# A change to a kernel

A Trainium2 kernel in raw Bass. Each change is traced through the code before it is run; then its result is given, and at the end why.

## The inputs

From the reference program:

~~~python
D_MODEL = 1024
BATCH = 1
SEQ = 512
DEPTH = 2
CHUNK = 64
LEFT_CHUNKS = 8
BAND = LEFT_CHUNKS + 1
N_HEADS = 16
HEAD_DIM = D_MODEL // N_HEADS
D_ATT = N_HEADS * HEAD_DIM
REL_CLIP = 128
N_REL = 2 * REL_CLIP + 1
D_RNN = ((4 * D_MODEL // 3 + 127) // 128) * 128
RNN_BLOCKS = 16
RNN_BLOCK_DIM = D_RNN // RNN_BLOCKS
CONV_WIDTH = 4
LRU_C = 8.0
D_FF = ((8 * D_MODEL // 3 + 127) // 128) * 128
EPS = 1e-6
IN_SPLITS = (D_RNN, 2 * D_RNN, 2 * D_RNN + D_ATT, 2 * D_RNN + 2 * D_ATT,
             2 * D_RNN + 3 * D_ATT, 2 * D_RNN + 3 * D_ATT + D_MODEL)
D_IN = 2 * D_RNN + 3 * D_ATT + 2 * D_MODEL
kernel_name = "hybrid_rglru_chunkattn_macaron"
_drawn_inputs = setup_inputs
def setup_inputs(seed: int = 0) -> dict:
    key = jax.random.key(seed)
    ks = jax.random.split(key, 32)
    nrm = lambda k, shape, scale: jax.random.normal(k, shape, jnp.float32) * scale
    gain = lambda k, shape: 1.0 + 0.02 * jax.random.normal(k, shape, jnp.float32)
    u = jax.random.uniform(ks[9], (DEPTH, D_RNN), jnp.float32, minval=0.9, maxval=0.999)
    a0 = u ** (1.0 / LRU_C)
    return {
        "x": nrm(ks[0], (BATCH, SEQ, D_MODEL), 1.0),
        "norm_ffn1": gain(ks[1], (DEPTH, D_MODEL)),
        "ffn1_w_gate": nrm(ks[2], (DEPTH, D_MODEL, D_FF), D_MODEL ** -0.5),
        "ffn1_w_up": nrm(ks[3], (DEPTH, D_MODEL, D_FF), D_MODEL ** -0.5),
        "ffn1_w_down": nrm(ks[4], (DEPTH, D_FF, D_MODEL), D_FF ** -0.5),
        "norm_mix": gain(ks[5], (DEPTH, D_MODEL)),
        "w_in": nrm(ks[6], (DEPTH, D_MODEL, D_IN), D_MODEL ** -0.5),
        "gate_bias": nrm(ks[7], (DEPTH, 2 * D_MODEL), 0.01),
        "conv_w": nrm(ks[8], (DEPTH, CONV_WIDTH, D_RNN), CONV_WIDTH ** -0.5),
        "conv_b": nrm(ks[10], (DEPTH, D_RNN), 0.01),
        "rg_w_a": nrm(ks[11], (DEPTH, RNN_BLOCKS, RNN_BLOCK_DIM, RNN_BLOCK_DIM), RNN_BLOCK_DIM ** -0.5),
        "rg_b_a": nrm(ks[12], (DEPTH, D_RNN), 0.01),
        "rg_w_x": nrm(ks[13], (DEPTH, RNN_BLOCKS, RNN_BLOCK_DIM, RNN_BLOCK_DIM), RNN_BLOCK_DIM ** -0.5),
        "rg_b_x": nrm(ks[14], (DEPTH, D_RNN), 0.01),
        "rg_lambda": jnp.log(a0) - jnp.log1p(-a0),
        "w_up_a": nrm(ks[15], (DEPTH, D_RNN, D_MODEL), D_RNN ** -0.5),
        "q_gain": gain(ks[16], (DEPTH, HEAD_DIM)),
        "k_gain": gain(ks[17], (DEPTH, HEAD_DIM)),
        "rel_table": nrm(ks[18], (DEPTH, N_HEADS, N_REL), 0.1),
        "w_up_b": nrm(ks[19], (DEPTH, D_ATT, D_MODEL), D_ATT ** -0.5),
        "w_out": nrm(ks[20], (DEPTH, D_MODEL, D_MODEL), D_MODEL ** -0.5),
        "norm_ffn2": gain(ks[21], (DEPTH, D_MODEL)),
        "ffn2_w_gate": nrm(ks[22], (DEPTH, D_MODEL, D_FF), D_MODEL ** -0.5),
        "ffn2_w_up": nrm(ks[23], (DEPTH, D_MODEL, D_FF), D_MODEL ** -0.5),
        "ffn2_w_down": nrm(ks[24], (DEPTH, D_FF, D_MODEL), D_FF ** -0.5),
    }
def setup_inputs(seed=0):
    import zlib
    import numpy as np
    out = dict(_drawn_inputs(seed))
    spreads = {}
    factors = {'norm_ffn1': 4.392,
     'norm_mix': 5.79,
     'gate_bias': 8.0,
     'rg_b_a': 23.293,
     'rg_b_x': 8.0,
     'q_gain': 8.0,
     'k_gain': 8.0,
     'rel_table': 7.362,
     'norm_ffn2': 4.984,
     'conv_b': 3.129}
    for name, (base, spread) in spreads.items():
        noise = np.random.default_rng([zlib.crc32(name.encode()), seed]).standard_normal(out[name].shape)
        drawn = base * np.exp(spread * noise) if base else spread * noise
        out[name] = __import__('jax').numpy.asarray(drawn.astype(out[name].dtype))
    for name, factor in factors.items():
        out[name] = (out[name] * factor).astype(out[name].dtype)
    return out
~~~

## The kernel

This version passes the check below. Parts that the changes do not touch are left out, as marked.

~~~python
from contextlib import ExitStack
import numpy as np
import concourse.bass as bass
from concourse import mybir
F32, F32R = mybir.dt.float32, mybir.dt.float32r
ACT, ALU = mybir.ActivationFunctionType, mybir.AluOpType
P = 128
D, S, DEPTH = 1024, 512, 2
HEADS, HD, CHUNK = 16, 64, 64
REL_CLIP, CONV, LRU_C, EPS = 128, 4, 8.0, 1e-6
RNN = ((4 * D // 3 + P - 1) // P) * P
RB = RNN // 16
FF = ((8 * D // 3 + P - 1) // P) * P
KD, KR, KF, KS = D // P, RNN // P, FF // P, S // P
PAIR = 2 * P
TURNS = FF // PAIR
SLOTS, AHEAD = 4, 3
CW = 4 * PAIR
XR0, YR0, Q0 = 0, RNN, 2 * RNN
K0, V0, G0 = Q0 + D, Q0 + 2 * D, Q0 + 3 * D
BANDS = [(m, g, k) for m in range(KR) for g in range(2) for k in (m - 1, m, m + 1) if 0 <= k < KR]
BPC = CW // P
RG_CHUNKS = -(-len(BANDS) // BPC)
G8 = [(0, 4), (4, 8)]
G22 = [(0, 4), (4, 8), (8, 12), (12, 16), (16, 20), (20, 22)]
G11A = [(0, 4), (4, 8), (8, 11)]
G11B = [(0, 3), (3, 6), (6, 9), (9, 11)]
UP_A = [G11A, G11A, G11B, G11B]
XR_CHUNKS = (KR // 2) * len(G8) + 1
FFN_CHUNKS = TURNS * 4 + (KD // 2) * len(G22)
MIX_CHUNKS = 2 * XR_CHUNKS + RG_CHUNKS + sum(map(len, UP_A)) + 2 * KD + 2 * KD + KD + KD + KD
CHUNKS = 2 * FFN_CHUNKS + MIX_CHUNKS
BEFORE_ATTENTION = FFN_CHUNKS + MIX_CHUNKS - 3 * KD
PAR, NPAR = {}, 0
# ... lines 35 to 38 left out
RELW = 2 * REL_CLIP + 1
RELPAD = 3 * P - 1
RELROW = 5 * P
LINE = 512
SMALL_END = 200
TURNED = [(0, KS * P, (0,)), (KS * P, KS * P, (1, 3)), (2 * KS * P, 2 * P, (2,))]
LATE, EARLY = (3, 2), (1, 0)
BANDS_HELD = 3
HALF_LN2 = 0.5 * float(np.log(2.0))
TINY = 1e-37
PER_TURN = {"hi_made": 4, "lo_made": 4, "chunk_begun": 4, "for_dve": 4, "silu_made": 2, "to_split": 2,
            "split_hi": 2, "split_lo": 2,
            **{f"bank_read{b}": 1 for b in range(4)}, **{f"raw_loaded{s}": 16 for s in range(SLOTS)}}
PER_LAYER = {
    "hi_made": CHUNKS, "lo_made": CHUNKS, "chunk_begun": CHUNKS, "for_act": 57, "for_dve": 147,
    "silu_made": 4 * TURNS,
    "square_made": 3 * KD + 2 * KD, "square_used": 3 * KD + 2 * KD, "rstd_made": 3,
    "to_split": 3 * KD + 4 * TURNS + KR + KD, "split_hi": 106, "split_lo": 98,
    "conv_begun": KR, "gated": KR, "tanh_made": KR, "logs_made": KR, "diff_made": KR, "drive_made": KR,
    "conv_step": 2 * KR, "scan_step": 2 * KR, "soft_step": 18, "lam_exp": 1, "decay_made": 1,
    "gelu_made": KR, "qk_made": 2 * KD, "qk_rstd": 2 * KD, "band_masked": 1,
    "scored": HEADS * KS, "exp_made": HEADS * KS, "inv_made": HEADS, "late_prob": HEADS * 2, "early_prob": HEADS * 2,
    "turned0": KD * 3, "turned1": KD * 3, "heads_out": KD, "gb_made": KD, "gb_act": KD,
    "bank_read0": 47, "bank_read1": 46, "bank_read2": 55, "bank_read3": 55,
    "bank_read4": 48, "bank_read5": 46, "bank_read6": 27, "bank_read7": 27,
    **{f"raw_loaded{s}": 16 * CHUNKS // SLOTS for s in range(SLOTS)},
    **{f"band_loaded{n}": 32 * len(range(n, HEADS, BANDS_HELD)) for n in range(BANDS_HELD)}, "par_loaded": 16}
class Count:
    def __init__(self, start):
        self.n, self.loops = start, {}
# ... lines 69 to 74 left out
    def __init__(self, sems, starts):
        self.names = {id(s): n for n, s in sems.items()}
        self.all = {n: Count(starts.get(n, 0)) for n in sems}
        self.open = {}
    def step(self, sem, by=1):
        self.all[self.names[id(sem)]].n += by
    def made(self, sem, by=1):
        self.step(sem, by)
        return by
    def now(self, sem, back=0):
        self.step(sem, -back)
        v = self.all[self.names[id(sem)]].value()
        self.step(sem, back)
        return v
    def next(self, sem, by=1):
        self.step(sem, by)
        return self.now(sem)
    def enter(self, kind, table, reg, first=0):
        self.open[kind] = (table, first, {n: c.n for n, c in self.all.items()})
        for n, c in self.all.items():
            c.loops[kind] = (reg, table.get(n, 0))
            c.n -= first * table.get(n, 0)
    def leave(self, kind, passes):
        table, first, before = self.open.pop(kind)
        for n, c in self.all.items():
            per = table.get(n, 0)
            made = c.n + first * per - before[n]
            assert made in (0, per), (kind, n, made, per)
            c.n = before[n] + made * (passes - first)
            del c.loops[kind]
def trunk(nc, x_in, w_gate1, w_up1, w_down1, w_in, rg_band, w_up_a, w_up_b, w_out, w_gate2, w_up2, w_down2,
          params, rel_rev, first_gain, out):
    rel_rows = nc.dram_tensor("rel_rows", (DEPTH * HEADS, RELROW), F32)
    rel_band = nc.dram_tensor("rel_band", (DEPTH * HEADS, P, S), F32)
    ctx = ExitStack()
    with ctx:
        def sb(name, shape, dt=F32):
            return ctx.enter_context(nc.sbuf_tensor(name, shape, dt))
        def sem(name):
            return ctx.enter_context(nc.semaphore(name))
        line_up = sb("line_up", [P, (LINE - (16384 + 4 * 32) % LINE) % LINE // 4])
        ident, ones, ones_head = sb("ident", [P, P]), sb("ones", [P, P]), sb("ones_head", [P, P])
# ... lines 117 to 122 left out
        next_gain = sb("next_gain", [P, KD])
        line_up_wide = sb("line_up_wide", [P, SMALL_END])
        x = sb("x", [P, KD, S])
        h_hi, h_lo = sb("h_hi", [P, KD, S], F32R), sb("h_lo", [P, KD, S], F32R)
        raw = sb("raw", [P, SLOTS, CW])
        whi, wlo = sb("whi", [P, SLOTS, CW], F32R), sb("wlo", [P, SLOTS, CW], F32R)
        tmp = sb("tmp", [P, 2, S])
        square = sb("square", [P, 2, S])
        rstd = square[:, 0, :]
        def views(*parts):
            made = []
            with ExitStack() as scope:
                for n, (name, shape, dt) in enumerate(parts):
                    made.append(scope.enter_context(nc.sbuf_tensor(name, shape, dt)))
            return made
        R = KR * S
        act_hi, act_lo, gate, _ = views(("act_hi", [P, KF, S], F32R), ("act_lo", [P, KF, S], F32R),
                                        ("gate", [P, 2, S], F32), ("pad_f", [P, 2048 - 8], F32))
        u, u_hi, u_lo, r = views(("u", [P, KR, S], F32), ("u_hi", [P, KR, S], F32R), ("u_lo", [P, KR, S], F32R),
                                 ("r", [P, KR, S], F32))
        _, scan, y = views(("pad_a", [P, R], F32), ("scan", [P, KR, S], F32), ("y", [P, KR, S], F32))
        ya_hi, _, ya_lo = views(("ya_hi", [P, KR, S], F32R), ("pad_b", [P, 2 * R], F32), ("ya_lo", [P, KR, S], F32R))
        TRI, N = P * (KS * (KS + 1) // 2), KD * S
# ... lines 146 to 149 left out
        o_hi, o_lo = views(("o_hi", [P, KD, S], F32R), ("o_lo", [P, KD, S], F32R))
        _, m_hi, m_lo = views(("pad_h", [P, 4 * N], F32), ("m_hi", [P, KD, S], F32R), ("m_lo", [P, KD, S], F32R))
        x_tok, rel_t = views(("x_tok", [P, KS, D], F32), ("rel_t", [DEPTH * HEADS, RELROW], F32))
        y_tok, = views(("y_tok", [P, KS, D], F32))
        prob = [p0, p1]
        qk = [q, k]
        pt = [[pt0[:, at:at + width] for at, width, _ in TURNED],
              [square[:, 0, :], square[:, 1, :], pt1_tail[:, :]]]
        bias_of = [tmp[:, 0, :], tmp[:, 1, :], band2[:, :]]
        ps = ctx.enter_context(nc.psum_tensor("ps", [P, 8, S], F32))
        hi_made, lo_made, chunk_begun = sem("hi_made"), sem("lo_made"), sem("chunk_begun")
        raw_loaded = [sem(f"raw_loaded{s}") for s in range(SLOTS)]
        for_act, for_dve = sem("for_act"), sem("for_dve")
        bank_read = [sem(f"bank_read{b}") for b in range(8)]
        silu_made = sem("silu_made")
        square_made, square_used, rstd_made = sem("square_made"), sem("square_used"), sem("rstd_made")
        to_split, split_hi, split_lo = sem("to_split"), sem("split_hi"), sem("split_lo")
        conv_begun, conv_step, gated, tanh_made = sem("conv_begun"), sem("conv_step"), sem("gated"), sem("tanh_made")
        logs_made, diff_made, drive_made = sem("logs_made"), sem("diff_made"), sem("drive_made")
        scan_step, soft_step = sem("scan_step"), sem("soft_step")
        lam_exp, decay_made = sem("lam_exp"), sem("decay_made")
        gelu_made, qk_made, qk_rstd = sem("gelu_made"), sem("qk_made"), sem("qk_rstd")
        scored, exp_made, inv_made = sem("scored"), sem("exp_made"), sem("inv_made")
        late_prob, early_prob = sem("late_prob"), sem("early_prob")
        turned, heads_out = [sem(f"turned{e}") for e in range(2)], sem("heads_out")
        gb_made, gb_act = sem("gb_made"), sem("gb_act")
        band_masked = sem("band_masked")
        band_loaded = [sem(f"band_loaded{n}") for n in range(BANDS_HELD)]
        par_loaded = sem("par_loaded")
# ... lines 179 to 196 left out
        rel_loaded, rel_padded, rel_stored, consts_made = (
            sem("rel_loaded"), sem("rel_padded"), sem("rel_stored"), sem("consts_made"))
        out_made, out_stored = [sem(f"out_made{h}") for h in range(2)], sem("out_stored")
        STARTS = {"lo_made": SLOTS}
        def counts(**starts):
            return Counts(counted, {**STARTS, **starts})
        def mix_bank(n):
            return 2 + n % 6
        XR_T, RG_T, YR_T, G_T, UA_T, QK_T = np.cumsum([0, KR, 2 * KR, KR, KD, KD]).tolist()
        V_BANKS = [2, 3, 4, 5, 6, 7, 4, 5]
        UB_T, OUT_T = 0, KD
        def score_bank(e, i):
            return 2 * e + i % 2
        TURN_BANK, OUT_BANK, GB_BANK = (4, 5), 6, 7
        block = ctx.enter_context(nc.Block())
        @block.sync
        def _(sp):
            C = counts(lo_made=0)
            place = [0]
            def load(src, shape):
                s = place[0] % SLOTS
                place[0] += 1
                sp.wait_ge(lo_made, C.next(lo_made))
                n = int(np.prod(shape))
                dst = raw[:, s, 0:n].rearrange("p (a b) -> p a b", a=shape[0]) if len(shape) == 2 else raw[:, s, 0:n]
                sp.dma_start(dst, src).then_inc(raw_loaded[s], 16)
            def rows(w, kt):
                return w.rearrange("l (k p) n -> p (l k) n", p=P)
            def pairs(w, kt, l, col, n_pairs, groups):
                v_ = rows(w, kt)
                for j in range(n_pairs):
                    for a, b in (groups[j] if isinstance(groups[0], list) else groups):
                        load(v_[:, bass.ds(l * kt + a, b - a), col + j * PAIR:col + (j + 1) * PAIR], (b - a, PAIR))
            def ffn(w_gate, w_up, w_down, l):
                g_, u_ = rows(w_gate, KD), rows(w_up, KD)
                with sp.Fori(0, TURNS) as i:
                    C.enter("turn", PER_TURN, i)
                    for w in (g_, u_):
                        for a, b in G8:
                            load(w[:, bass.ds(l * KD + a, 4), bass.ds(i * PAIR, PAIR)], (4, PAIR))
                    C.leave("turn", TURNS)
                pairs(w_down, KF, l, 0, KD // 2, G22)
            x_t = x_in.rearrange("b (t p) d -> p (b t) d", p=P)
            for n in range(KS):
                sp.dma_start(x_tok[:, n, :], x_t[:, n, :]).then_inc(x_loaded[n], 16)
            sp.dma_start(next_gain[:, :], first_gain).then_inc(gain_loaded, 16)
            sp.dma_start(rel_t[:, RELPAD:RELPAD + RELW], rel_rev).then_inc(rel_loaded, 16)
            with sp.Fori(0, DEPTH) as l:
                C.enter("layer", PER_LAYER, l)
                sp.wait_ge(par_free, l + 1)
                sp.dma_start(par[:, :].rearrange("p (a n) -> p a n", a=1),
                             params.rearrange("l p n -> p l n")[:, bass.ds(l, 1), :]).then_inc(par_loaded, 16)
                ffn(w_gate1, w_up1, w_down1, l)
                win = rows(w_in, KD)
# ... lines 251 to 289 left out
                        load(up_b[:, bass.ds(l * KD + a, b - a), j * PAIR:(j + 1) * PAIR], (b - a, PAIR))
                pairs(w_out, KD, l, 0, KD // 2, G8)
                ffn(w_gate2, w_up2, w_down2, l)
                C.leave("layer", DEPTH)
            for _ in range(AHEAD):
                load(rows(w_up_b, KD)[:, 0:4, 0:PAIR], (4, PAIR))
            out_t = out.rearrange("b (t p) d -> p (b t) d", p=P)
            for t in range(KS):
                for half in range(2):
                    sp.wait_ge(out_made[half], t + 1)
                    at = slice(half * S, (half + 1) * S)
                    sp.dma_start(out_t[:, t, at], y_tok[:, t, at]).then_inc(out_stored, 16)
            sp.wait_ge(out_stored, 2 * KS * 16)
        @block.gpsimd
        def _(pool):
            C = counts()
            nc.gpsimd.memset(soft[:, 0, :], 0.0).then_inc(chunk_begun, AHEAD)
            nc.gpsimd.memset(soft[:, 1, :], 0.0).then_inc(square_used, 2)
            nc.gpsimd.memset(soft[:, 2, :], 0.0).then_inc(par_free, 1)
            nc.gpsimd.memset(ident[:, :], 0.0).then_inc(consts_made, 1)
            nc.gpsimd.memset(ones[:, :], 1.0).then_inc(lo_made, SLOTS)
            nc.gpsimd.memset(ones_head[:, :], 0.0).then_inc(consts_made, 1)
            pool.wait_ge(consts_made, 2)
            nc.gpsimd.affine_select(out=ident[:, :], in_=ident[:, :], compare_op=ALU.not_equal, fill=1.0, base=0,
                                    pattern=[[-1, P]], channel_multiplier=1).then_inc(consts_made, 1)
            nc.gpsimd.memset(ones_head[0:HD, 0:HD], 1.0).then_inc(consts_made, 1)
            pool.wait_ge(consts_made, 4)
            nc.gpsimd.memset(ones_head[HD:P, HD:P], 1.0).then_inc(consts_made, 1)
            pool.wait_ge(consts_made, 5)
            def lo(c, s):
                pool.wait_ge(hi_made, c + 1)
                nc.gpsimd.tensor_tensor(wlo[:, s, :], raw[:, s, :], whi[:, s, :].bitcast(F32), ALU.subtract
                                        ).then_inc(lo_made, 1)
            for c in range(AHEAD):
                lo(c, c)
            with pool.Fori(0, DEPTH) as l:
                C.enter("layer", PER_LAYER, l)
                with pool.Fori(0, BEFORE_ATTENTION // SLOTS - 1) as n:
                    for s in range(SLOTS):
                        lo(l * CHUNKS + n * SLOTS + (AHEAD + s), (AHEAD + s) % SLOTS)
                def ring(c):
                    lo(l * CHUNKS + BEFORE_ATTENTION + c, (BEFORE_ATTENTION + c) % SLOTS)
                ring(-1)
                ring(0)
                ring(1)
                ring(2)
                for t in range(KD):
                    ring(AHEAD + t)
                with pool.Fori(0, (CHUNKS - BEFORE_ATTENTION - KD) // SLOTS) as n:
                    for s in range(SLOTS):
                        lo(l * CHUNKS + n * SLOTS + (BEFORE_ATTENTION + KD + AHEAD + s), (AHEAD + s) % SLOTS)
                C.leave("layer", DEPTH)
        @block.scalar
        def _(act):
            C = counts()
            place = [0]
            def ring(n=1):
                for _ in range(n):
                    s = place[0] % SLOTS
                    place[0] += 1
                    act.wait_ge(chunk_begun, C.next(chunk_begun))
                    act.wait_ge(raw_loaded[s], C.next(raw_loaded[s], 16))
                    nc.scalar.activation(whi[:, s, :], raw[:, s, :], ACT.Copy).then_inc(hi_made, C.made(hi_made))
            def col(name, j=0):
                return par[:, PAR[name] + j:PAR[name] + j + 1]
            def read(b, dst, func, **how):
                act.wait_ge(for_act, C.next(for_act))
                nc.scalar.activation(dst, ps[:, b, :], func, **how).then_inc(bank_read[b], C.made(bank_read[b]))
            def hi_of(dst, src):
                act.wait_ge(to_split, C.next(to_split))
                nc.scalar.activation(dst, src, ACT.Copy).then_inc(split_hi, C.made(split_hi))
            def squared(t, src):
                act.wait_ge(square_used, C.next(square_used))
                nc.scalar.activation(square[:, t % 2, :], src, ACT.Square).then_inc(square_made, C.made(square_made))
            def summed(ahead):
                C.step(square_used, ahead)
                act.wait_ge(square_used, C.now(square_used))
                C.step(square_used, -ahead)
            def rstd_from(b):
                act.preload_act_table_set("natural_log_exp_and_others")
                summed(2)
                nc.scalar.activation(rstd, ps[:, b, :], ACT.Ln, scale=1.0 / D, bias=EPS
                                     ).then_inc(bank_read[b], C.made(bank_read[b]))
                act.wait_ge(bank_read[b], C.now(bank_read[b]))
                nc.scalar.activation(rstd, rstd, ACT.Exp, scale=-0.5).then_inc(rstd_made, C.made(rstd_made))
            def renewed(t, b, to_ffn):
                C.step(bank_read[b])
                if to_ffn:
                    hi_of(h_hi[:, t, :], tmp[:, t % 2, :])
                else:
                    act.wait_ge(bank_read[b], C.now(bank_read[b]))
                if to_ffn or t < KD - 2:
                    squared(t, x[:, t, :])
                else:
                    C.step(square_used)
                    nc.scalar.activation(tmp[:, t % 2, :], x[:, t, :], ACT.Square
                                         ).then_inc(square_made, C.made(square_made))
            def ffn(to_ffn):
                with act.Fori(0, TURNS) as i:
                    C.enter("turn", PER_TURN, i)
                    ring(2)
                    for m in range(2):
                        C.step(bank_read[m])
                        act.wait_ge(bank_read[m], C.now(bank_read[m]))
                        nc.scalar.activation(gate[:, m, :], gate[:, m, :], ACT.Silu
                                             ).then_inc(silu_made, C.made(silu_made))
                    ring(2)
                    for m in range(2):
                        C.step(bank_read[2 + m])
                        hi_of(act_hi[:, :, :].rearrange("p k s -> p (k s)")[:, bass.ds((i * 2 + m) * S, S)],
                              tmp[:, m, :])
                    C.leave("turn", TURNS)
                for j in range(KD // 2):
                    ring(len(G22))
                    for t in (2 * j, 2 * j + 1):
                        renewed(t, 4 + t % 4, to_ffn)
            for t in range(KD + 1):
                if t < KD:
                    act.wait_ge(for_act, C.next(for_act))
                    nc.scalar.activation(x[:, t, :], ps[:, t, :], ACT.Copy
                                         ).then_inc(bank_read[t], C.made(bank_read[t]))
# ... lines 411 to 418 left out
            act.wait_ge(rel_stored, 16)
            act.dma_start(rel_band[:, :, :], bass.AP(rel_rows, P - 1, [[RELROW, DEPTH * HEADS], [-1, P], [1, S]])
                          ).then_inc(rel_stored, 16)
            with act.Fori(0, DEPTH) as l:
                C.enter("layer", PER_LAYER, l)
                C.step(par_loaded, 16)
                rstd_from(4)
                C.step(soft_step, 2)
                act.wait_ge(soft_step, C.now(soft_step))
                nc.scalar.activation(soft[:, 1, :], soft[:, 1, :], ACT.Exp, scale=-1.0
                                     ).then_inc(lam_exp, C.made(lam_exp))
                C.step(soft_step, 16)
                ffn(False)
# ... lines 432 to 440 left out
                def conv_hi(t):
                    act.wait_ge(bank_read[mix_bank(XR_T + t)], C.now(bank_read[mix_bank(XR_T + t)]))
                    nc.scalar.activation(u_hi[:, t, :], u[:, t, :], ACT.Copy).then_inc(split_hi, C.made(split_hi))
# ... lines 444 to 577 left out
                        ring(2)
                    renewed(t, mix_bank(OUT_T + t), True)
                rstd_from(4)
                ffn(True)
                C.leave("layer", DEPTH)
            for t in range(KS):
                act.wait_ge(for_act, C.next(for_act))
                nc.scalar.activation(y_tok[:, t, 0:S], ps[:, 2 * t, :], ACT.Copy).then_inc(out_made[0], 1)
        @block.vector
        def _(dve):
            C = counts(square_used=2)
            def col(name, j=0):
                return par[:, PAR[name] + j:PAR[name] + j + 1]
            def lo_of(dst, src, hi):
                dve.wait_ge(split_hi, C.next(split_hi))
                nc.vector.tensor_tensor(dst, src, hi.bitcast(F32), ALU.subtract).then_inc(split_lo, C.made(split_lo))
            def added(t):
                dve.wait_ge(square_made, C.next(square_made, 2 if t == 1 else 1))
# ... lines 596 to 605 left out
            def renewed(t, gain, first=False):
                if t >= 2 or not first:
                    dve.wait_ge(split_lo, C.now(split_lo))
                nc.vector.tensor_scalar(tmp[:, t % 2, :], x[:, t, :], gain, None, ALU.mult
                                        ).then_inc(to_split, C.made(to_split))
                if t >= 1:
                    lo_of(h_lo[:, t - 1, :], tmp[:, (t - 1) % 2, :], h_hi[:, t - 1, :])
                if t >= 2:
                    added(t - 1)
                if t == KD - 1:
                    lo_of(h_lo[:, t, :], tmp[:, t % 2, :], h_hi[:, t, :])
                    C.step(square_made)
                    C.step(square_used, 2)
            def norm(name):
                C.step(bank_read[0])
                dve.wait_ge(rstd_made, C.next(rstd_made))
                def scaled(t):
                    nc.vector.scalar_tensor_tensor(tmp[:, t % 2, :], x[:, t, :], col(name, t), rstd, ALU.mult,
                                                   ALU.mult).then_inc(to_split, C.made(to_split))
                scaled(0)
                scaled(1)
                for t in range(KD):
                    lo_of(h_lo[:, t, :], tmp[:, t % 2, :], h_hi[:, t, :])
                    if t + 2 < KD:
                        dve.wait_ge(split_lo, C.now(split_lo))
                        scaled(t + 2)
            def ffn(to_ffn):
                with dve.Fori(0, TURNS) as i:
                    C.enter("turn", PER_TURN, i)
                    for m in range(2):
                        dve.wait_ge(for_dve, C.next(for_dve))
                        nc.vector.tensor_tensor(gate[:, m, :], ps[:, m, :], rstd, ALU.mult
                                                ).then_inc(bank_read[m], C.made(bank_read[m]))
                    for m in range(2):
                        dve.wait_ge(split_lo, C.now(split_lo, 1 - m))
                        dve.wait_ge(for_dve, C.next(for_dve))
                        nc.vector.tensor_tensor(tmp[:, m, :], ps[:, 2 + m, :], rstd, ALU.mult
                                                ).then_inc(bank_read[2 + m], C.made(bank_read[2 + m]))
                    for m in range(2):
                        dve.wait_ge(silu_made, C.next(silu_made))
                        dve.wait_ge(bank_read[2 + m], C.now(bank_read[2 + m]))
                        nc.vector.tensor_tensor(tmp[:, m, :], tmp[:, m, :], gate[:, m, :], ALU.mult
                                                ).then_inc(to_split, C.made(to_split))
                    for m in range(2):
                        at = bass.ds((i * 2 + m) * S, S)
                        lo_of(act_lo[:, :, :].rearrange("p k s -> p (k s)")[:, at], tmp[:, m, :],
                              act_hi[:, :, :].rearrange("p k s -> p (k s)")[:, at])
                    C.leave("turn", TURNS)
                for t in range(KD):
                    dve.wait_ge(for_dve, C.next(for_dve))
                    nc.vector.scalar_tensor_tensor(x[:, t, :], ps[:, 4 + t % 4, :], 0.5, x[:, t, :], ALU.mult, ALU.add
                                                   ).then_inc(bank_read[4 + t % 4], C.made(bank_read[4 + t % 4]))
                    if to_ffn:
                        dve.wait_ge(bank_read[4 + t % 4], C.now(bank_read[4 + t % 4]))
                        renewed(t, next_gain[:, t:t + 1])
                    else:
                        squares_behind(t)
# ... lines 663 to 668 left out
                C.step(bank_read[t])
                dve.wait_ge(bank_read[t], C.now(bank_read[t]))
                renewed(t, next_gain[:, t:t + 1], True)
            with dve.Fori(0, DEPTH) as l:
                C.enter("layer", PER_LAYER, l)
                dve.wait_ge(par_loaded, C.next(par_loaded, 16))
                lam = par[:, PAR["lam"]:PAR["lam"] + KR]
                neg, z, c, e = (soft[:, n, :] for n in range(4))
                nc.vector.tensor_scalar(neg, lam, -1.0, None, ALU.mult).then_inc(soft_step, C.made(soft_step))
                dve.wait_ge(soft_step, C.now(soft_step))
                nc.vector.tensor_tensor(z, neg, lam, ALU.max).then_inc(soft_step, C.made(soft_step))
                C.step(bank_read[4])
                dve.wait_ge(rstd_made, C.next(rstd_made))
# ... lines 682 to 734 left out
                def yr_out(t):
                    dve.wait_ge(for_dve, C.next(for_dve))
                    nc.vector.tensor_copy(y[:, t, :], ps[:, mix_bank(YR_T + t), :]
                                      ).then_inc(bank_read[mix_bank(YR_T + t)], C.made(bank_read[mix_bank(YR_T + t)]))
# ... lines 739 to 882 left out
                C.step(bank_read[4])
                dve.wait_ge(rstd_made, C.next(rstd_made))
                nc.vector.tensor_copy(next_gain[:, :], par[:, PAR["ffn1_next"]:PAR["ffn1_next"] + KD]
                                      ).then_inc(par_free, 1)
                ffn(True)
                C.leave("layer", DEPTH)
            for t in range(KS):
                dve.wait_ge(for_dve, C.next(for_dve))
                nc.vector.tensor_copy(y_tok[:, t, S:D], ps[:, 2 * t + 1, :]).then_inc(out_made[1], 1)
        @block.tensor
        def _(pe):
            C = counts(square_used=2)
# ... lines 895 to 909 left out
            def columns(s, at, m):
                return whi[:, s, at + m * P:at + (m + 1) * P], wlo[:, s, at + m * P:at + (m + 1) * P]
            def pair(groups, kt, banks, hi, lo, ready, wait, behind=None):
                for g, (a, z) in enumerate(groups):
                    s = chunk()
                    for m, b in enumerate(banks):
                        if g == 0:
                            pe.wait_ge(bank_read[b], C.now(bank_read[b]))
                        for kk in range(a, z):
                            if wait and m == 0:
                                pe.wait_ge(split_lo, C.next(split_lo))
                            ins = product(b, *columns(s, (kk - a) * PAIR, m), hi[:, kk, :], lo[:, kk, :],
                                          kk == 0, kk == kt - 1)
                        if g == len(groups) - 1:
                            ins.then_inc(ready, C.made(ready))
                            C.step(bank_read[b])
                    if behind:
                        behind(g)
# ... lines 928 to 934 left out
            def summed(b, parts):
                last = len(parts) - 1
                C.step(square_made, KD - last)
                pe.wait_ge(square_used, C.next(square_used, KD - last - 1))
                pe.wait_ge(bank_read[b], C.now(bank_read[b]))
                for n, part in enumerate(parts):
                    if n:
                        pe.wait_ge(square_made, C.next(square_made))
                    pe.matmul(ps[:, b, :], ones[:, :], part, start=n == 0, stop=n == last
                              ).then_inc(square_used, C.made(square_used))
                C.step(bank_read[b])
            def ffn():
                pair(G8, KD, (0, 1), h_hi, h_lo, for_dve, True,
                     lambda g: g == 0 and summed(4, [square[:, 0, :], square[:, 1, :]]))
                pair(G8, KD, (2, 3), h_hi, h_lo, for_dve, False)
                with pe.Fori(1, TURNS) as i:
                    C.enter("turn", PER_TURN, i, 1)
                    pair(G8, KD, (0, 1), h_hi, h_lo, for_dve, False)
                    pair(G8, KD, (2, 3), h_hi, h_lo, for_dve, False)
                    C.leave("turn", TURNS)
                for j in range(KD // 2):
                    pair(G22, KF, (4 + 2 * (j % 2), 5 + 2 * (j % 2)), act_hi, act_lo, for_dve, j == 0)
            pe.wait_ge(consts_made, 5)
            for n in range(KS):
                pe.wait_ge(x_loaded[n], 16)
                for t in range(KD):
                    ins = pe.transpose(ps[:, t, n * P:(n + 1) * P], x_tok[:, n, t * P:(t + 1) * P], ident[:, :])
                    if n == KS - 1:
                        ins.then_inc(for_act, C.made(for_act))
                        C.step(bank_read[t])
            with pe.Fori(0, DEPTH) as l:
                C.enter("layer", PER_LAYER, l)
                ffn()
                summed(0, [square[:, 1, :], tmp[:, 0, :], tmp[:, 1, :]])
                for t in range(0, KR - 1, 2):
# ... lines 970 to 1106 left out
                for m in range(2):
                    b = mix_bank(UB_T + m)
                    for kk in range(*G8[1]):
                        ins = product(b, *columns(s, (kk - G8[1][0]) * PAIR, m), o_hi[:, kk, :], o_lo[:, kk, :],
                                      False, kk == KD - 1)
                    ins.then_inc(for_dve, C.made(for_dve))
                    C.step(bank_read[b])
                for t in range(2, KD, 2):
                    pair(G8, KD, (mix_bank(UB_T + t), mix_bank(UB_T + t + 1)), o_hi, o_lo, for_dve, False)
                for t in range(0, KD, 2):
                    pair(G8, KD, (mix_bank(OUT_T + t), mix_bank(OUT_T + t + 1)), m_hi, m_lo, for_dve, t == 0)
                ffn()
                C.leave("layer", DEPTH)
            for b in range(1, 8):
                pe.wait_ge(bank_read[b], C.now(bank_read[b]))
            for t in range(KS):
                for half in range(2):
                    for n in range(KD // 2):
                        ins = pe.transpose(ps[:, 2 * t + half, n * P:(n + 1) * P],
                                           x[:, half * (KD // 2) + n, t * P:(t + 1) * P], ident[:, :])
                    ins.then_inc(for_dve if half else for_act, C.made(for_dve if half else for_act))
def tri(i):
    return P * (i * (i + 1) // 2)
def kernel(**inputs):
    import concourse.bacc as bacc
    from concourse.bass_utils import run_bass_kernel_spmd as run
    a = {n: np.ascontiguousarray(v) for n, v in inputs.items()}
    def tiles(v):
        return v.reshape(DEPTH, -1, P).transpose(0, 2, 1)
    conv = a["conv_w"].reshape(DEPTH, CONV * RNN)
    params = np.concatenate(
        [tiles(v) for v in (np.roll(a["norm_ffn1"], -1, axis=0), a["norm_mix"], a["norm_ffn2"], a["gate_bias"])]
        + [tiles(conv)]
        + [tiles(a[n]) for n in ("conv_b", "rg_b_a", "rg_b_x", "rg_lambda")]
        + [np.concatenate([a[n], a[n]], axis=1)[:, :, None] for n in ("q_gain", "k_gain")], axis=2)
    band = np.zeros((DEPTH, P, len(BANDS) * P), np.float32)
    for n, (m, g, kk) in enumerate(BANDS):
        for blk in range(RNN // RB):
            r0, r1 = max(blk * RB, kk * P), min((blk + 1) * RB, (kk + 1) * P)
            c0, c1 = max(blk * RB, m * P), min((blk + 1) * RB, (m + 1) * P)
            if r0 < r1 and c0 < c1:
                w = a["rg_w_x" if g else "rg_w_a"]
                band[:, r0 - kk * P:r1 - kk * P, n * P + c0 - m * P:n * P + c1 - m * P] = \
                    w[:, blk, r0 - blk * RB:r1 - blk * RB, c0 - blk * RB:c1 - blk * RB]
    rel = a["rel_table"][:, :, ::-1].reshape(DEPTH * HEADS, RELW)
    arrays = {
        "x": a["x"], "w_gate1": a["ffn1_w_gate"], "w_up1": a["ffn1_w_up"], "w_down1": a["ffn1_w_down"],
        "w_in": a["w_in"], "rg_band": band, "w_up_a": a["w_up_a"], "w_up_b": a["w_up_b"], "w_out": a["w_out"],
        "w_gate2": a["ffn2_w_gate"], "w_up2": a["ffn2_w_up"], "w_down2": a["ffn2_w_down"], "params": params,
        "rel_rev": rel, "first_gain": tiles(a["norm_ffn1"])[0],
    }
    arrays = {f"in_{n}": np.ascontiguousarray(v) for n, v in arrays.items()}
    nc = bacc.Bacc("TRN2", target_bir_lowering=False, num_devices=1)
    args = [nc.dram_tensor(n, v.shape, mybir.dt.from_np(v.dtype), kind="ExternalInput").ap()
            for n, v in arrays.items()]
    args.append(nc.dram_tensor("out", (1, S, D), F32, kind="ExternalOutput").ap())
    trunk(nc, *args)
    return run(nc, [arrays], core_ids=[0]).results[0]["out"]
~~~

## The check

Each version is built for the chip and then run in the instruction-level simulator with its race detector on. The run must end, and the outputs must be finite and agree with the reference within bounds. A version can fail by a data race, a semaphore race, a deadlock, NaN or inf, wrong values, a read of memory that it has not written, or a refusal by the build. The simulator fills memory that was never written with NaN and refuses most reads of bytes that still belong to an earlier tile. The race detector takes semaphore waits and drains, with what follows from them, as order. Queue order serves between TensorE's matmuls and transposes, except in the row-tile case below; on another engine it does not order a compute instruction's write after an earlier compute instruction's read, whatever the distance. It also counts as data races, when nothing orders them, two engines on one PSUM bank and 32-partition quadrant, reads included; two matmuls from different row tiles of one tiling mode into one bank and quadrant; and two Pool instructions in which different Q7 cores both read or both write the same 16 partitions, the cores being counted from each operand's start partition. A wait on an engine's compute instruction covers its earlier compute instructions. Most reads of SBUF or PSUM bytes last written under another tensor's name are refused, padding included.

## Change 1, to the kernel above

~~~diff
--- before.py
+++ after.py
@@ -43,26 +43,13 @@
 SMALL_END = 200
 TURNED = [(0, KS * P, (0,)), (KS * P, KS * P, (1, 3)), (2 * KS * P, 2 * P, (2,))]
 LATE, EARLY = (3, 2), (1, 0)
+ENDS = [(0, KD // 2), (KD // 2, KD - 2), (KD - 2, KD - 1), (KD - 1, KD)]
 BANDS_HELD = 3
 HALF_LN2 = 0.5 * float(np.log(2.0))
 TINY = 1e-37
 PER_TURN = {"hi_made": 4, "lo_made": 4, "chunk_begun": 4, "for_dve": 4, "silu_made": 2, "to_split": 2,
             "split_hi": 2, "split_lo": 2,
             **{f"bank_read{b}": 1 for b in range(4)}, **{f"raw_loaded{s}": 16 for s in range(SLOTS)}}
-PER_LAYER = {
-    "hi_made": CHUNKS, "lo_made": CHUNKS, "chunk_begun": CHUNKS, "for_act": 57, "for_dve": 147,
-    "silu_made": 4 * TURNS,
-    "square_made": 3 * KD + 2 * KD, "square_used": 3 * KD + 2 * KD, "rstd_made": 3,
-    "to_split": 3 * KD + 4 * TURNS + KR + KD, "split_hi": 106, "split_lo": 98,
-    "conv_begun": KR, "gated": KR, "tanh_made": KR, "logs_made": KR, "diff_made": KR, "drive_made": KR,
-    "conv_step": 2 * KR, "scan_step": 2 * KR, "soft_step": 18, "lam_exp": 1, "decay_made": 1,
-    "gelu_made": KR, "qk_made": 2 * KD, "qk_rstd": 2 * KD, "band_masked": 1,
-    "scored": HEADS * KS, "exp_made": HEADS * KS, "inv_made": HEADS, "late_prob": HEADS * 2, "early_prob": HEADS * 2,
-    "turned0": KD * 3, "turned1": KD * 3, "heads_out": KD, "gb_made": KD, "gb_act": KD,
-    "bank_read0": 47, "bank_read1": 46, "bank_read2": 55, "bank_read3": 55,
-    "bank_read4": 48, "bank_read5": 46, "bank_read6": 27, "bank_read7": 27,
-    **{f"raw_loaded{s}": 16 * CHUNKS // SLOTS for s in range(SLOTS)},
-    **{f"band_loaded{n}": 32 * len(range(n, HEADS, BANDS_HELD)) for n in range(BANDS_HELD)}, "par_loaded": 16}
 class Count:
     def __init__(self, start):
         self.n, self.loops = start, {}
@@ -110,6 +97,12 @@
     with ctx:
         def sb(name, shape, dt=F32):
             return ctx.enter_context(nc.sbuf_tensor(name, shape, dt))
+        def views(*parts):
+            made = []
+            with ExitStack() as scope:
+                for n, (name, shape, dt) in enumerate(parts):
+                    made.append(scope.enter_context(nc.sbuf_tensor(name, shape, dt)))
+            return made
         def sem(name):
             return ctx.enter_context(nc.semaphore(name))
         line_up = sb("line_up", [P, (LINE - (16384 + 4 * 32) % LINE) % LINE // 4])
@@ -123,18 +116,14 @@
         next_gain = sb("next_gain", [P, KD])
         line_up_wide = sb("line_up_wide", [P, SMALL_END])
         x = sb("x", [P, KD, S])
-        h_hi, h_lo = sb("h_hi", [P, KD, S], F32R), sb("h_lo", [P, KD, S], F32R)
+        h_hi, h_lo = views(("h_hi", [P, KD, S], F32R), ("h_lo", [P, KD, S], F32R))
+        y_tok, = views(("y_tok", [P, KS, D], F32))
+        sb("h_and_y_tok", [P, 2, KD, S])
         raw = sb("raw", [P, SLOTS, CW])
         whi, wlo = sb("whi", [P, SLOTS, CW], F32R), sb("wlo", [P, SLOTS, CW], F32R)
         tmp = sb("tmp", [P, 2, S])
         square = sb("square", [P, 2, S])
         rstd = square[:, 0, :]
-        def views(*parts):
-            made = []
-            with ExitStack() as scope:
-                for n, (name, shape, dt) in enumerate(parts):
-                    made.append(scope.enter_context(nc.sbuf_tensor(name, shape, dt)))
-            return made
         R = KR * S
         act_hi, act_lo, gate, _ = views(("act_hi", [P, KF, S], F32R), ("act_lo", [P, KF, S], F32R),
                                         ("gate", [P, 2, S], F32), ("pad_f", [P, 2048 - 8], F32))
@@ -150,7 +139,6 @@
         o_hi, o_lo = views(("o_hi", [P, KD, S], F32R), ("o_lo", [P, KD, S], F32R))
         _, m_hi, m_lo = views(("pad_h", [P, 4 * N], F32), ("m_hi", [P, KD, S], F32R), ("m_lo", [P, KD, S], F32R))
         x_tok, rel_t = views(("x_tok", [P, KS, D], F32), ("rel_t", [DEPTH * HEADS, RELROW], F32))
-        y_tok, = views(("y_tok", [P, KS, D], F32))
         prob = [p0, p1]
         qk = [q, k]
         pt = [[pt0[:, at:at + width] for at, width, _ in TURNED],
@@ -197,6 +185,7 @@
         rel_loaded, rel_padded, rel_stored, consts_made = (
             sem("rel_loaded"), sem("rel_padded"), sem("rel_stored"), sem("consts_made"))
         out_made, out_stored = [sem(f"out_made{h}") for h in range(2)], sem("out_stored")
+        end_turned = [sem(f"end_turned{h}") for h in range(2)]
         STARTS = {"lo_made": SLOTS}
         def counts(**starts):
             return Counts(counted, {**STARTS, **starts})
@@ -241,8 +230,8 @@
                 sp.dma_start(x_tok[:, n, :], x_t[:, n, :]).then_inc(x_loaded[n], 16)
             sp.dma_start(next_gain[:, :], first_gain).then_inc(gain_loaded, 16)
             sp.dma_start(rel_t[:, RELPAD:RELPAD + RELW], rel_rev).then_inc(rel_loaded, 16)
-            with sp.Fori(0, DEPTH) as l:
-                C.enter("layer", PER_LAYER, l)
+            for l in range(DEPTH):
+                final = l == DEPTH - 1
                 sp.wait_ge(par_free, l + 1)
                 sp.dma_start(par[:, :].rearrange("p (a n) -> p a n", a=1),
                              params.rearrange("l p n -> p l n")[:, bass.ds(l, 1), :]).then_inc(par_loaded, 16)
@@ -290,16 +279,14 @@
                         load(up_b[:, bass.ds(l * KD + a, b - a), j * PAIR:(j + 1) * PAIR], (b - a, PAIR))
                 pairs(w_out, KD, l, 0, KD // 2, G8)
                 ffn(w_gate2, w_up2, w_down2, l)
-                C.leave("layer", DEPTH)
-            for _ in range(AHEAD):
-                load(rows(w_up_b, KD)[:, 0:4, 0:PAIR], (4, PAIR))
             out_t = out.rearrange("b (t p) d -> p (b t) d", p=P)
-            for t in range(KS):
-                for half in range(2):
-                    sp.wait_ge(out_made[half], t + 1)
-                    at = slice(half * S, (half + 1) * S)
-                    sp.dma_start(out_t[:, t, at], y_tok[:, t, at]).then_inc(out_stored, 16)
-            sp.wait_ge(out_stored, 2 * KS * 16)
+            half = KS // 2
+            for c, (a, b) in enumerate(ENDS):
+                for n in range(2):
+                    sp.wait_ge(out_made[n], c + 1)
+                    sp.dma_start(out_t[:, n * half:(n + 1) * half, a * P:b * P],
+                                 y_tok[:, n * half:(n + 1) * half, a * P:b * P]).then_inc(out_stored, 16)
+            sp.wait_ge(out_stored, 2 * len(ENDS) * 16)
         @block.gpsimd
         def _(pool):
             C = counts()
@@ -322,11 +309,11 @@
                                         ).then_inc(lo_made, 1)
             for c in range(AHEAD):
                 lo(c, c)
-            with pool.Fori(0, DEPTH) as l:
-                C.enter("layer", PER_LAYER, l)
+            for l in range(DEPTH):
+                final = l == DEPTH - 1
                 with pool.Fori(0, BEFORE_ATTENTION // SLOTS - 1) as n:
                     for s in range(SLOTS):
-                        lo(l * CHUNKS + n * SLOTS + (AHEAD + s), (AHEAD + s) % SLOTS)
+                        lo(n * SLOTS + (l * CHUNKS + AHEAD + s), (AHEAD + s) % SLOTS)
                 def ring(c):
                     lo(l * CHUNKS + BEFORE_ATTENTION + c, (BEFORE_ATTENTION + c) % SLOTS)
                 ring(-1)
@@ -335,10 +322,11 @@
                 ring(2)
                 for t in range(KD):
                     ring(AHEAD + t)
-                with pool.Fori(0, (CHUNKS - BEFORE_ATTENTION - KD) // SLOTS) as n:
+                with pool.Fori(0, (CHUNKS - BEFORE_ATTENTION - KD) // SLOTS - final) as n:
                     for s in range(SLOTS):
-                        lo(l * CHUNKS + n * SLOTS + (BEFORE_ATTENTION + KD + AHEAD + s), (AHEAD + s) % SLOTS)
-                C.leave("layer", DEPTH)
+                        lo(n * SLOTS + (l * CHUNKS + BEFORE_ATTENTION + KD + AHEAD + s), (AHEAD + s) % SLOTS)
+                if final:
+                    lo(DEPTH * CHUNKS - 1, SLOTS - 1)
         @block.scalar
         def _(act):
             C = counts()
@@ -384,7 +372,7 @@
                     C.step(square_used)
                     nc.scalar.activation(tmp[:, t % 2, :], x[:, t, :], ACT.Square
                                          ).then_inc(square_made, C.made(square_made))
-            def ffn(to_ffn):
+            def ffn(to_ffn, ends=False):
                 with act.Fori(0, TURNS) as i:
                     C.enter("turn", PER_TURN, i)
                     ring(2)
@@ -400,9 +388,12 @@
                               tmp[:, m, :])
                     C.leave("turn", TURNS)
                 for j in range(KD // 2):
-                    ring(len(G22))
+                    ring(len(G22) - (AHEAD if ends and j == KD // 2 - 1 else 0))
                     for t in (2 * j, 2 * j + 1):
-                        renewed(t, 4 + t % 4, to_ffn)
+                        if ends:
+                            C.step(bank_read[4 + t % 4])
+                        else:
+                            renewed(t, 4 + t % 4, to_ffn)
             for t in range(KD + 1):
                 if t < KD:
                     act.wait_ge(for_act, C.next(for_act))
@@ -419,8 +410,8 @@
             act.wait_ge(rel_stored, 16)
             act.dma_start(rel_band[:, :, :], bass.AP(rel_rows, P - 1, [[RELROW, DEPTH * HEADS], [-1, P], [1, S]])
                           ).then_inc(rel_stored, 16)
-            with act.Fori(0, DEPTH) as l:
-                C.enter("layer", PER_LAYER, l)
+            for l in range(DEPTH):
+                final = l == DEPTH - 1
                 C.step(par_loaded, 16)
                 rstd_from(4)
                 C.step(soft_step, 2)
@@ -578,11 +569,11 @@
                         ring(2)
                     renewed(t, mix_bank(OUT_T + t), True)
                 rstd_from(4)
-                ffn(True)
-                C.leave("layer", DEPTH)
-            for t in range(KS):
-                act.wait_ge(for_act, C.next(for_act))
-                nc.scalar.activation(y_tok[:, t, 0:S], ps[:, 2 * t, :], ACT.Copy).then_inc(out_made[0], 1)
+                ffn(True, final)
+            for c, (a, b) in enumerate(ENDS):
+                act.wait_ge(end_turned[0], c + 1)
+                nc.scalar.activation(y_tok[:, 0:KS // 2, a * P:b * P], ps[:, 0:KS // 2, end_columns(a, b)], ACT.Copy
+                                     ).then_inc(out_made[0], 1)
         @block.vector
         def _(dve):
             C = counts(square_used=2)
@@ -629,7 +620,7 @@
                     if t + 2 < KD:
                         dve.wait_ge(split_lo, C.now(split_lo))
                         scaled(t + 2)
-            def ffn(to_ffn):
+            def ffn(to_ffn, ends=False):
                 with dve.Fori(0, TURNS) as i:
                     C.enter("turn", PER_TURN, i)
                     for m in range(2):
@@ -655,7 +646,13 @@
                     dve.wait_ge(for_dve, C.next(for_dve))
                     nc.vector.scalar_tensor_tensor(x[:, t, :], ps[:, 4 + t % 4, :], 0.5, x[:, t, :], ALU.mult, ALU.add
                                                    ).then_inc(bank_read[4 + t % 4], C.made(bank_read[4 + t % 4]))
-                    if to_ffn:
+                    if ends:
+                        for c in {KD - 3: (0, 1), KD - 1: (2, 3)}.get(t, ()):
+                            a, b = ENDS[c]
+                            dve.wait_ge(end_turned[1], c + 1)
+                            nc.vector.tensor_copy(y_tok[:, KS // 2:KS, a * P:b * P],
+                                                  ps[:, KS // 2:KS, end_columns(a, b)]).then_inc(out_made[1], 1)
+                    elif to_ffn:
                         dve.wait_ge(bank_read[4 + t % 4], C.now(bank_read[4 + t % 4]))
                         renewed(t, next_gain[:, t:t + 1])
                     else:
@@ -669,8 +666,8 @@
                 C.step(bank_read[t])
                 dve.wait_ge(bank_read[t], C.now(bank_read[t]))
                 renewed(t, next_gain[:, t:t + 1], True)
-            with dve.Fori(0, DEPTH) as l:
-                C.enter("layer", PER_LAYER, l)
+            for l in range(DEPTH):
+                final = l == DEPTH - 1
                 dve.wait_ge(par_loaded, C.next(par_loaded, 16))
                 lam = par[:, PAR["lam"]:PAR["lam"] + KR]
                 neg, z, c, e = (soft[:, n, :] for n in range(4))
@@ -884,11 +881,7 @@
                 dve.wait_ge(rstd_made, C.next(rstd_made))
                 nc.vector.tensor_copy(next_gain[:, :], par[:, PAR["ffn1_next"]:PAR["ffn1_next"] + KD]
                                       ).then_inc(par_free, 1)
-                ffn(True)
-                C.leave("layer", DEPTH)
-            for t in range(KS):
-                dve.wait_ge(for_dve, C.next(for_dve))
-                nc.vector.tensor_copy(y_tok[:, t, S:D], ps[:, 2 * t + 1, :]).then_inc(out_made[1], 1)
+                ffn(True, final)
         @block.tensor
         def _(pe):
             C = counts(square_used=2)
@@ -943,7 +936,26 @@
                     pe.matmul(ps[:, b, :], ones[:, :], part, start=n == 0, stop=n == last
                               ).then_inc(square_used, C.made(square_used))
                 C.step(bank_read[b])
-            def ffn():
+            def end_turn(c):
+                a, b = ENDS[c]
+                for n in range(2):
+                    for t in range(n * KS // 2, (n + 1) * KS // 2):
+                        for f in range(a, b):
+                            at = f % (KD // 2) * P
+                            ins = pe.transpose(ps[:, t, at:at + P], x[:, f, t * P:(t + 1) * P], ident[:, :])
+                    ins.then_inc(end_turned[n], 1)
+            def ending(g):
+                if g == 0:
+                    for b in range(KS):
+                        pe.wait_ge(bank_read[b], C.now(bank_read[b]))
+                    end_turn(0)
+                if g == 2:
+                    for b in (4, 5):
+                        pe.wait_ge(bank_read[b], C.now(bank_read[b]))
+                    for n in range(2):
+                        pe.wait_ge(out_made[n], 1)
+                    end_turn(1)
+            def ffn(ends=False):
                 pair(G8, KD, (0, 1), h_hi, h_lo, for_dve, True,
                      lambda g: g == 0 and summed(4, [square[:, 0, :], square[:, 1, :]]))
                 pair(G8, KD, (2, 3), h_hi, h_lo, for_dve, False)
@@ -953,7 +965,8 @@
                     pair(G8, KD, (2, 3), h_hi, h_lo, for_dve, False)
                     C.leave("turn", TURNS)
                 for j in range(KD // 2):
-                    pair(G22, KF, (4 + 2 * (j % 2), 5 + 2 * (j % 2)), act_hi, act_lo, for_dve, j == 0)
+                    pair(G22, KF, (4 + 2 * (j % 2), 5 + 2 * (j % 2)), act_hi, act_lo, for_dve, j == 0,
+                         ending if ends and j == KD // 2 - 1 else None)
             pe.wait_ge(consts_made, 5)
             for n in range(KS):
                 pe.wait_ge(x_loaded[n], 16)
@@ -962,8 +975,8 @@
                     if n == KS - 1:
                         ins.then_inc(for_act, C.made(for_act))
                         C.step(bank_read[t])
-            with pe.Fori(0, DEPTH) as l:
-                C.enter("layer", PER_LAYER, l)
+            for l in range(DEPTH):
+                final = l == DEPTH - 1
                 ffn()
                 summed(0, [square[:, 1, :], tmp[:, 0, :], tmp[:, 1, :]])
                 for t in range(0, KR - 1, 2):
@@ -1115,16 +1128,12 @@
                     pair(G8, KD, (mix_bank(UB_T + t), mix_bank(UB_T + t + 1)), o_hi, o_lo, for_dve, False)
                 for t in range(0, KD, 2):
                     pair(G8, KD, (mix_bank(OUT_T + t), mix_bank(OUT_T + t + 1)), m_hi, m_lo, for_dve, t == 0)
-                ffn()
-                C.leave("layer", DEPTH)
-            for b in range(1, 8):
+                ffn(final)
+            for c, b in ((2, 6), (3, 7)):
                 pe.wait_ge(bank_read[b], C.now(bank_read[b]))
-            for t in range(KS):
-                for half in range(2):
-                    for n in range(KD // 2):
-                        ins = pe.transpose(ps[:, 2 * t + half, n * P:(n + 1) * P],
-                                           x[:, half * (KD // 2) + n, t * P:(t + 1) * P], ident[:, :])
-                    ins.then_inc(for_dve if half else for_act, C.made(for_dve if half else for_act))
+                end_turn(c)
+def end_columns(a, b):
+    return slice(a % (KD // 2) * P, (a % (KD // 2) + b - a) * P)
 def tri(i):
     return P * (i * (i + 1) // 2)
 def kernel(**inputs):
~~~

### Trace

1. The diff, in order:
   - `ENDS` = [(0,4),(4,6),(6,7),(7,8)] is added and `PER_LAYER` removed.
   - `views` moves up. `h_hi`/`h_lo` become views, `y_tok` a view at the same start, and `h_and_y_tok` reserves the bytes.
   - `end_turned[0..1]` is a new semaphore pair.
   - The layer loops become Python loops on all five engines.
   - SP drops the three extra loads and stores `y_tok` in eight pieces.
   - Pool runs one ring trip fewer in the last layer, plus one `lo`.
   - ACT and DVE get `ends` in `ffn` and copy PSUM banks 0-1 and 2-3.
   - PE gets `end_turn` and `ending`. The tail turns columns 6 and 7 after `bank_read[6]` and `bank_read[7]`.

2. Space. `h_hi` and `h_lo` take 8·512·4 = 16384 bytes each; `h_and_y_tok` is 2·8·512·4 = 32768. `y_tok` is 4·1024·4 = 16384 and lies exactly on `h_hi`. The sum does not change, and the later addresses stay put.

3. Does a `y_tok` write meet a live `h_hi`? PE reads `h_hi` last in the gate and up turns of the final `ffn`. Both copiers wait on `end_turned`, incremented by PE transposes issued after those matmuls, and a wait on an engine's compute instruction covers its earlier compute instructions. ACT's writes and DVE's `lo_of` reads of `h_hi` were waited for by PE through `split_lo`. SP reads only bytes written under the name `y_tok`. This place is sound.

4. Counts. FF=2816, KF=22, KR=11, TURNS=11, so FFN_CHUNKS=44+24=68. MIX_CHUNKS=22+8+14+16+16+24=100, CHUNKS=236 and BEFORE_ATTENTION=144. Python unrolling carries `C` forward by what each engine makes; the old assertion in `leave` had forced each used count to equal the table, so the values are the same. The lines of `Count.value` are left out.

5. Pool ring. Before the layers: chunks 0-2. Layer 0: 35 trips give 3..142, then 143, 144..146 and 147..154, then 21 trips give 155..238. Layer 1 starts at 239. Its last loop has 20 trips from 391, giving 391..470, and `lo(471, 3)` follows; 471 % 4 = 3. Complete, with the right slot.

6. ACT ring and SP. ACT makes 3 + 236 + 236 - 3 = 472 copies if the left-out start rings AHEAD times. SP makes 472 loads; load 472 needs `lo_made` ≥ 472, which is 4 + 468, so chunk 467 must be split. That needs no later load.

7. Can PE's wait for `out_made[0]` ≥ 1 at g == 2 deadlock? The last down pair covers chunks 466..471, so g = 2 is chunk 468. ACT must finish `ring(3)` before its end copies. Its last copy, 471, waits for `chunk_begun` ≥ 472 = 3 + 469, which is chunk 468 begun. The body of `chunk` is left out, but by its name and count the increment belongs to the beginning of g = 2, before `behind(2)`. ACT then copies piece 0. DVE has finished t = 5 from pair j = 2 and waits `end_turned[1]` ≥ 1, already made. No cycle shows.

8. Does `end_turn(0)` read finished `x`? The wait for banks 4 and 5 at j = 2 covers x[0], x[1]. The wait for banks 6 and 7 at j = 3, g == 0 covers x[2], x[3]. Banks 0..3 are waited for explicitly, so DVE's gate and up reads are over. For piece 1, `bank_read[4]` and `[5]` cover x[4], x[5].

9. Indices. Piece 0: `end_columns(0,4)` = 0:512, into y_tok columns 0:512. Piece 1: 0:256 into 512:768. Piece 2: 256:384 into 768:896. Piece 3: 384:512 into 896:1024. PE writes at `f % 4 * P` = the same columns, banks t = 0..3. ACT takes banks 0, 1 and DVE takes 2, 3. ACT and VectorE may read PSUM and write SBUF, so operands and values fit.

10. Bank order for pieces 0 and 1. Within `end_turn(0)`, ACT may read banks 0-1 while PE writes 2-3: different banks. Before `end_turn(1)` PE waits `out_made[n]` ≥ 1 for both n, so piece 0's reads are over. These are closed.

11. Bank order for piece 2. The tail is:
   `for c, b in ((2, 6), (3, 7)): pe.wait_ge(bank_read[b], C.now(bank_read[b]))`, then `end_turn(c)`.
   `end_turn(2)` writes columns 256:384 of banks 0..3. Is ACT's piece-1 read of banks 0, 1 (columns 0:256) over? That copy waits `end_turned[0]` ≥ 2 and raises `out_made[0]` to 2. PE never waits for 2; only SP does. `bank_read[6]` is raised by DVE at t = 6, and DVE waits for nothing of ACT's copy. ACT's rings lie before its copies and carry no order for them. The piece-1 read on ACT is therefore unordered with PE's write to the same banks. DVE's piece-1 copy does precede its t = 6 instruction, so banks 2 and 3 are ordered here.

12. Bank order for piece 3. `end_turn(3)` waits only for `bank_read[7]`, which DVE raises at t = 7 before its copies of pieces 2 and 3. Then:
   - DVE's piece-2 copy waits `end_turned[1]` ≥ 3 and reads banks 2-3, while PE goes on to write columns 384:512 of those banks.
   - ACT's piece-2 copy, after `end_turned[0]` ≥ 3, reads banks 0-1 likewise.
   
   The columns are disjoint, which preserves the bytes logically, but the Trainium skill's PSUM page says that TensorE writes and ScalarE or VectorE reads on one bank and quadrant collide even at disjoint columns. The check counts exactly this as a data race. All four quadrants are touched on both sides.

13. Does some other wait close it? `out_made` is waited for by PE only at value 1. `for_dve` and `chunk_begun` are PE's own. `lo_made` for chunk 471 precedes ACT's end copies. Nothing printed orders them.

14. The stores: eight DMAs add 16 each, the wait is for 128, and the pieces are disjoint. Nothing is wrong there.

15. Weighing. Buffers, counts, indices and the wait at g == 2 hold. The tail's bank sharing is not ordered on any schedule: first piece 1 on ACT against `end_turn(2)`, then piece 2 on ACT and DVE against `end_turn(3)`. The forecast is a PSUM bank race.

Verdict before the run: it fails with a data race (chance of passing: 4 in 100).

### Result

The version failed with a data race.

~~~text
PsumBankConflict: PSUM bank conflict (core 0): PE WRITE(ps) and the earlier Activation READ(ps) both use PSUM bank 0, partitions 0-31, and nothing orders them: the earlier instruction is Activation instruction #1428 and engine PE is only synchronized with Activation instructions through #1427.
Prior Instruction I-3750 : ACT Activation wait:S[end_turned0]>=2 out=[dt.float32@y_tok_set+512:[[4096, 128], [1024, 2], [1, 256]]] in=[dt.float32@ps_set:[[4096, 128], [512, 2], [1, 256]], 0, 1, 0] func=ActivationFunctionType.Copy  update:S[out_made0]++1
Current Instruction I-15526 :  PE Matmult wait:S[bank_read6]>=55 out=[dt.float32@ps_set+256:[[4096, 128], [1, 128]]] in=[dt.float32@ident_set:[[128, 128], [1, 128]], dt.float32@x_set+3072:[[4096, 128], [1, 128]]] start_tensor_calc=True stop_tensor_calc=True is_transpose=True tile_size=(128, 128) tile_position=(0, 0) 
~~~

## Trying a fix

Steps 11 and 12 found this. ACT's #1428, reading bank 0 columns 0:256 under `end_turned0` ≥ 2, is piece 1; PE's transpose at `ps_set+256`, waiting `bank_read6` ≥ 55, is `end_turn(2)`. PE knows ACT only through #1427. The tail must wait for both `out_made` at c.

~~~diff
--- before.py
+++ after.py
@@ -1132,4 +1132,6 @@
             for c, b in ((2, 6), (3, 7)):
                 pe.wait_ge(bank_read[b], C.now(bank_read[b]))
+                for n in range(2):
+                    pe.wait_ge(out_made[n], c)
                 end_turn(c)
 def end_columns(a, b):
~~~

Before `end_turn(2)` PE waits for the copies of pieces 0 and 1 on ACT and DVE, and before `end_turn(3)` for piece 2's. DVE makes its second copy at t = 5 and its third after t = 7, needing only `end_turned[1]` ≥ 3, which `end_turn(2)` has raised, so no cycle arises. No semaphore total or space changes. What remains is a fault hidden behind the first, perhaps in left-out lines; the printed counts and addresses make it unlikely. Chance of passing: 90 in 100.

The patched version passed the check.

The run confirms that the two waits close the conflict at banks 0 to 3 without deadlock; the patched version was not run on a chip. It cures the fault: PE now waits for ACT's copy of piece 1 before `end_turn(2)`, and for both copies of piece 2 before `end_turn(3)`. The try's "must wait for both `out_made` at c" goes too far at c = 2: `bank_read[6]` already covers DVE's piece-1 copy, so only `out_made[0]` was missing there.

## Why change 1 failed

The deciding rule comes from the check, and from the Trainium skill's PSUM page: two engines on one bank and quadrant conflict even at disjoint columns, unless something orders them. Before the change the tail gave each bank to one output half, filled it with four transposes, and then signalled its one reader. No bank was written again after that, so no wait on a copy was needed.

By the skill page, overlapping accesses raise `PSUM_COLLISION` and give wrong reads. The named pair likely lies too far apart in time to overlap, with three groups of matmuls between. Piece 3's writes against the piece-2 reads are close enough that harm is likely. Neither was run on a chip.

The trace in hindsight. Step 11 decided it. Step 13 is false in "`lo_made` for chunk 471 precedes ACT's end copies": only ACT's `whi` copy of chunk 471 comes earlier on that queue. Pool's split follows it, and the waits of the copies of pieces 0 and 1 do not cover it. Those of pieces 2 and 3 likely do, because PE turns these pieces after its matmuls on chunk 471; the waits of `chunk` are left out. The conclusion of step 13 stands, since that split gives PE no order after the copies either.

The second fault, step 12, was never reported by a run of its own. In the patched version the waits for `out_made[0]` and `out_made[1]` ≥ 3 before `end_turn(3)` close it. Steps 6 and 7 rested on left-out lines (ACT's first rings and `chunk`). The failing run reached the PE tail, so the wait at g == 2 did not hang. The chunk counts, recounted, hold.

To carry over. When a tail is split into pieces that reuse PSUM banks at different columns, list for each write, by bank and quadrant, which earlier reads there by other engines the writer has waited for. A wait on one reader's semaphore covers another engine's copy only where the copy's completion followed from that reader's own waits, directly or through other engines' waits, before it raised the semaphore.
